# A change to a kernel

A Trainium2 kernel in raw Bass. Each change is traced through the code before it is run; then its result is given, and at the end why.

## The inputs

From the reference program:

~~~python
D_MODEL = 1024
BATCH = 1
SEQ = 512
DEPTH = 1
DEC_BATCH = 8
DEC_SEQ = 8
PAST_LEN = 4096
PAGE_SIZE = 128
RET_HEADS = 4
RET_DK = 128
RET_DV = 128
GLA_HEADS = 4
GLA_DK = 64
GLA_DV = 128
GLA_GATE_RANK = 16
GLA_GATE_NORM = 16.0
CHUNK = 64
ROPE_BASE = 10000.0
N_EXPERTS = 64
TOP_K = 8
N_GROUPS = 8
TOPK_GROUPS = 4
EXPERT_FF = 256
SHARED_FF = 256
ROUTED_SCALE = 2.5
MOE_BLOCK = 128
EPS = 1e-6
RET_QK_W = RET_HEADS * RET_DK
RET_V_W = RET_HEADS * RET_DV
GLA_QK_W = GLA_HEADS * GLA_DK
GLA_V_W = GLA_HEADS * GLA_DV
MIX_W = RET_V_W + GLA_V_W
IN_WIDTHS = (RET_QK_W, RET_QK_W, RET_V_W, RET_V_W,
             GLA_QK_W, GLA_QK_W, GLA_V_W, GLA_V_W, GLA_GATE_RANK)
IN_W = sum(IN_WIDTHS)
IN_SPLITS = tuple(int(s) for s in np.cumsum(IN_WIDTHS)[:-1])
kernel_name = "hybrid_retention_gla_moe_step"
_drawn_inputs = setup_inputs
def setup_inputs(seed: int = 0) -> dict:
    key = jax.random.key(seed)
    ks = jax.random.split(key, 32)
    f32 = jnp.float32
    def nrm(k, shape, scale):
        return jax.random.normal(k, shape, f32) * scale
    L = DEPTH
    D = D_MODEL
    return {
        "x_prompt": nrm(ks[0], (BATCH, SEQ, D), 1.0),
        "x_sample": nrm(ks[1], (DEC_BATCH, DEC_SEQ, D), 1.0),
        "state_ret": nrm(ks[2], (L, DEC_BATCH, RET_HEADS, RET_DK, RET_DV), 0.5),
        "state_gla": nrm(ks[3], (L, DEC_BATCH, GLA_HEADS, GLA_DK, GLA_DV), 1.0),
        "c_prompt": nrm(ks[4], (BATCH, D), 1.0),
        "c_sample": nrm(ks[5], (DEC_BATCH, D), 1.0),
        "w_ada": nrm(ks[6], (L, D, 6 * D), 0.2 * D ** -0.5),
        "b_ada": nrm(ks[7], (L, 6 * D), 0.02),
        "norm_pre_mix": 1.0 + nrm(ks[8], (L, D), 0.05),
        "norm_post_mix": 1.0 + nrm(ks[9], (L, D), 0.05),
        "norm_pre_ffn": 1.0 + nrm(ks[10], (L, D), 0.05),
        "norm_post_ffn": 1.0 + nrm(ks[11], (L, D), 0.05),
        "w_in": nrm(ks[12], (L, D, IN_W), D ** -0.5),
        "gla_gate_up": nrm(ks[13], (L, GLA_GATE_RANK, GLA_QK_W), GLA_GATE_RANK ** -0.5),
        "gla_gate_bias": nrm(ks[14], (L, GLA_QK_W), 0.1),
        "ret_norm_w": 1.0 + nrm(ks[15], (L, RET_HEADS, RET_DV), 0.05),
        "ret_norm_b": nrm(ks[16], (L, RET_HEADS, RET_DV), 0.02),
        "gla_norm_w": 1.0 + nrm(ks[17], (L, GLA_HEADS, GLA_DV), 0.05),
        "w_out": nrm(ks[18], (L, MIX_W, D), MIX_W ** -0.5),
        "w_router": nrm(ks[19], (L, D, N_EXPERTS), D ** -0.5),
        "router_bias": nrm(ks[20], (L, N_EXPERTS), 0.01),
        "w_exp_gate": nrm(ks[21], (L, N_EXPERTS, D, EXPERT_FF), D ** -0.5),
        "w_exp_up": nrm(ks[22], (L, N_EXPERTS, D, EXPERT_FF), D ** -0.5),
        "w_exp_down": nrm(ks[23], (L, N_EXPERTS, EXPERT_FF, D), EXPERT_FF ** -0.5),
        "w_sh_gate": nrm(ks[24], (L, D, SHARED_FF), D ** -0.5),
        "w_sh_up": nrm(ks[25], (L, D, SHARED_FF), D ** -0.5),
        "w_sh_down": nrm(ks[26], (L, SHARED_FF, D), SHARED_FF ** -0.5),
    }
def setup_inputs(seed=0):
    import zlib
    import numpy as np
    out = dict(_drawn_inputs(seed))
    spreads = {}
    factors = {'norm_post_mix': 6.328,
     'norm_pre_ffn': 2.808,
     'norm_post_ffn': 8.0,
     'ret_norm_w': 6.888,
     'ret_norm_b': 8.0,
     'gla_norm_w': 5.802}
    for name, (base, spread) in spreads.items():
        noise = np.random.default_rng([zlib.crc32(name.encode()), seed]).standard_normal(out[name].shape)
        drawn = base * np.exp(spread * noise) if base else spread * noise
        out[name] = jnp.asarray(drawn.astype(out[name].dtype))
    for name, factor in factors.items():
        out[name] = (out[name] * factor).astype(out[name].dtype)
    return out
~~~

## The kernel

This version passes the check below. Parts that the changes do not touch are left out, as marked.

~~~python
import concourse.bass as bass
from concourse import mybir
from concourse.alu_op_type import AluOpType as ALU
from contextlib import ExitStack
import numpy as np
F32 = mybir.dt.float32
F32R = mybir.dt.float32r
BF16 = mybir.dt.bfloat16
I32 = mybir.dt.int32
U32 = mybir.dt.uint32
ACT = mybir.ActivationFunctionType
AX = mybir.AxisListType
P = 128
D = 1024
KT = D // P
SEQ, SB, SS = 512, 8, 8
# ... lines 17 to 19 left out
NT = PT + 1
# ... lines 21 to 32 left out
IN_W = C_GA + RANK
# ... lines 34 to 39 left out
NCOND = 1 + SB
# ... lines 41 to 54 left out
PARTS = ((0, 4), (4, SPLIT))
# ... lines 56 to 138 left out
def hybrid_step(nc, x_prompt, x_sample, state_ret, state_gla, c_prompt, c_sample, w_ada, b_ada, norm_pre_mix,
# ... lines 140 to 143 left out
    with ctx:
# ... lines 145 to 151 left out
        GW = 300
        NG = IN_W // GW
# ... lines 154 to 191 left out
        cond = region(_consts["dret"][0] + D, D, rows=NCOND)
        NC1 = KT // 2
# ... lines 194 to 198 left out
        scale1 = region(_consts["dret_s"][0] + 3 * KT, KT, NCOND)
        shift1 = region(_consts["dret_s"][0] + 3 * KT + KT * NCOND, KT, NCOND)
# ... lines 201 to 206 left out
        condT = sb("condT", [P, KT, NCOND])
# ... lines 208 to 306 left out
        ps = ctx.enter_context(nc.psum_tensor("ps", [P, 8, 512], F32))
        xT_ps = ps[:, 4:6, :].rearrange("p b (q n) -> p (b q) n", n=XQ)[:, :, 0:T]
        s_const = sem("consts_in")
# ... lines 310 to 316 left out
        s_cTs = sem("condT_ready")
        s_mod = sem("mod_psum")
        s_mod_ev = sem("mod_rows_ready")
# ... lines 320 to 329 left out
        s_wlo = sem("w_in_low_ready")
# ... lines 331 to 340 left out
        s_v = sem("vector_step")
# ... lines 342 to 418 left out
        s_kept = sem("slot_info_kept_ready")
        s_idx = sem("gather_index_ready")
        s_xg = [sem("x_rows_in0"), sem("x_rows_in1")]
        s_xt = sem("xT_psum")
        s_xth = sem("xT_high_and_raw_ready")
        s_xtl = sem("xT_low_ready")
        s_ghi = sem("w_gate_up_high_ready")
        s_glo = sem("w_gate_up_low_ready")
        s_gu = sem("gate_up_psum")
        s_si = sem("silu_ready")
        s_act = sem("act_ready")
        s_at = sem("actT_psum")
        s_ath = sem("actT_high_ready")
        s_ate = sem("actT_low_ready")
        s_y = sem("y_psum")
        s_ya = sem("y_rows_ready")
        s_ys = [sem(f"y_rows_out{b}") for b in range(U)]
        s_tick = sem("rows_scattered")
        s_free = sem("y_rows_free")
        s_wt = sem("slot_weight_and_row_ready")
        s_pulse = sem("gpsimd_pulse")
        s_sq = sem("head_squares_ready")
        s_rowtile = sem("row_tile_changed")
        s_yb = [sem(f"rank_rows_in{t}") for t in range(NT)]
        s_add = sem("combined")
        s_q3 = sem("ffn_square_sum")
        s_r3 = sem("ffn_rstd")
        s_fin = sem("out_ready")
        s_out = sem("outputs_stored")
        GS_BANK, GO_BANK = (5, 0), (7, 1)
        D_BANK, END_BANK = 7, 1
        SY_BANK = (0, 2)
        SGU_BANK = (5, 3)
        RT_BANK = (4, 4, 4, 2, 4)
        SHT_BANK = (6, 7, 6, 6, 5)
        GKV_BANK = (6, 6, 6, 6, 6, 5, 5, 5)
        def gla_sample_out(h):
            return ps[h // 2 * NS:(h // 2 + 1) * NS, GO_BANK[h % 2], h * DV:(h + 1) * DV]
        block = ctx.enter_context(nc.Block())
        def tok_rows(a_prompt, a_sample, t):
            return a_prompt[0, t * P:(t + 1) * P, :] if t < PT else a_sample.rearrange("b s d -> (b s) d")
        def last_turn(eng):
            return eng.value_load(tab[0:1, 3, 0:1], min_val=-(-MIN_BLOCKS // U) - 1, max_val=-(-MAX_BLOCKS // U) - 1)
        @block.sync
        def _(sp):
            sp.dma_start(cond[0:1, :], c_prompt[:, :]).then_inc(s_cond, 16)
            sp.dma_start(cond[1:NCOND, :], c_sample[:, :]).then_inc(s_cond, 16)
            sp.dma_start(arena[:, 0:FIRST_W], consts[:, 0:FIRST_W]).then_inc(s_const, 16)
            def load_mod1(c):
# ... lines 468 to 479 stand in the diff
            load_mod1(2)
            sp.wait_ge(s_mod, 1)
            load_mod1(3)
            sp.wait_ge(s_wlo, 1)
            load_win(1)
# ... lines 485 to 496 stand in the diff
            sp.dma_start(s0_ret, state_ret[0].rearrange("b h d v -> d b h v")).then_inc(s_st, 16)
            for c in range(4):
                sp.dma_start(mod2_bias[c * CG:c * CG + 1], b_ada[0:1, 2 * D:6 * D].rearrange("a (g c n) -> a g c n", g=2, c=4)[:, :, c])\
                    .then_inc(s_rows, 16)
            for g, c, w in ((0, 0, norm_post_mix), (1, 0, norm_pre_ffn), (1, 2, norm_post_ffn)):
                for half in range(2):
                    sp.dma_start(mod2[(c + half) * CG:(c + half + 1) * CG, g], w[0:1, half * 512:half * 512 + 512].broadcast_to([CG, 512]))\
                        .then_inc(s_rows, 16)
            def load_mod2(i):
                if i >= 4:
                    sp.wait_ge(s_ada, i - 3)
                g, k = i // KT, i % KT
                sp.dma_start(w_mod2[i % 4].rearrange("p c n -> p (c n)"),
                             w_ada[0, k * P:(k + 1) * P, 2 * D + g * 2 * D:4 * D + g * 2 * D]).then_inc(s_wada[i % 4], 16)
            def store_mod2(g):
                sp.wait_ge(s_fold, NC1 + 1 + g)
                sp.dma_start(mod_rows[g * P:(g + 1) * P, :], mod2[:, g]).then_inc(s_mst, 16)
            mod_row = mod_rows.rearrange("(g c r) n -> g r c n", g=2, c=4)
            mod_all = mod_rows.rearrange("(c r) n -> r c n", c=8)
            def load_w_out(k, n, s):
                sp.dma_start(w_out_buf[:, k:k + n], w_out[0, k * P:(k + n) * P].rearrange("(k p) n -> p k n", p=P)).then_inc(s, 16)
            def store_ret_state(h):
                sp.wait_ge(s_rkve, 2 * h + 2)
                sp.dma_start(ret_s[0, :, h].rearrange("b d v -> d b v"), s0_ret[:, :, h, :]).then_inc(s_out, 16)
            load_mod2(0)
            load_mod2(1)
            for h in range(H):
                sp.dma_start(s0_gla[(h % 2) * GK:(h % 2 + 1) * GK, :, h // 2, :],
                             state_gla[0, :, h].rearrange("b d v -> d b v")).then_inc(s_rows, 16)
            store_ret_state(0)
            sp.wait_ge(s_ro, 2)
            sp.wait_ge(s_rso, 4)
            load_mod2(2)
            for h in range(1, H - 1):
                store_ret_state(h)
            sp.wait_ge(s_ro, H)
            sp.wait_ge(s_rso, 2 * H)
            load_mod2(3)
            sp.wait_ge(s_rste, 1)
            sp.dma_start(ret_p[0, 0].rearrange("h d v -> d h v"), ret_out).then_inc(s_st, 16)
            store_ret_state(H - 1)
            for n, w in enumerate((ret_norm_w, ret_norm_b, gla_norm_w)):
                sp.dma_start(head_w[:, n], w.rearrange("a h v -> a (h v)").broadcast_to([P, RET_W])).then_inc(s_small, 16)
            for i in range(4, 12):
                load_mod2(i)
            sp.wait_ge(s_st, 16 * 2)
            sp.wait_ge(s_gm, NT)
            load_w_out(6, 2, s_wout)
            store_mod2(0)
# ... lines 546 to 633 left out
            with sp.Fori(0, last) as i:
# ... lines 635 to 673 left out
        def _(g):
            steps = [0]
            def step(ins):
                steps[0] += 1
                ins.then_inc(s_g, 1)
                g.wait_ge(s_g, steps[0])
# ... lines 680 to 736 left out
            with g.Fori(1, last) as i:
                turn(i, False)
            turn(last, True)
            g.wait_ge(s_ys[U - 1], 16 * last + 16)
            g.sem_inc(s_tick, 1)
            for n, t in enumerate(LAST_ORDER):
                R = ROWS[t]
                g.wait_ge(s_q3, n + 1)
                inverse_root(rstd[0:R, 3, t:t + 1], ss[0:R, 3, t:t + 1], 1, D, s_r3)
        @block.scalar
        def _(a):
            steps = [0]
            def step(ins):
                steps[0] += 1
                ins.then_inc(s_a, 1)
                a.wait_ge(s_a, steps[0])
            def high_part(g, b):
                a.wait_ge(s_win, 16 * g + 16)
                if not (isinstance(g, int) and g < 2):
                    a.wait_ge(s_pj, g * NT - NT)
                a.activation(w_hi[b][:, :, :], w_in_buf, ACT.Copy).then_inc(s_whi, 1)
            a.sem_inc(s_pj_ev, PT)
            a.sem_inc(s_ya, 1)
            a.wait_ge(s_cond, 32)
            a.activation(cond, cond, ACT.Silu).then_inc(s_silu, 1)
            def square(t):
                R = ROWS[t]
                if t < 2:
                    a.wait_ge(s_x[t], 16)
                elif t < PT:
                    a.wait_ge(s_fx, 16)
                else:
                    a.wait_ge(s_rows, 32)
                if t:
                    a.wait_ge(s_ss, t)
                a.activation(square_junk[0:R], x_tile[t][0:R], ACT.Square, accum_out=ss[0:R, 0, t:t + 1]).then_inc(s_ss, 1)
            def xT_first_half(t):
                R = ROWS[t]
                a.wait_ge(s_tr, 2 * t + 1)
                a.activation(xT[:, 0:4, t * P:t * P + R], ps[:, 2 * (t % 2)].rearrange("p (k r) -> p k r", k=4)[:, :, 0:R],
                             ACT.Copy).then_inc(s_hT, 1)
            def mod1_rows(c):
                a.wait_ge(s_mod, c + 1)
                if c >= 2:
                    a.wait_ge(s_mod_T, c - 1)
                a.activation(mod1[c % 2], ps[:, 5 + c % 2], ACT.Copy).then_inc(s_mod_ev, 1)
            def hT_high_part(c):
                a.wait_ge(s_fold, c + 1)
                if c == 0:
                    a.wait_ge(s_hT, NT)
# ... lines 787 to 806 stand in the diff
                    a.activation(proj[0:ROWS[t], t, bass.ds(g * GW, GW)], ps[0:ROWS[t], t, 0:GW],
                                 ACT.Copy).then_inc(s_pj_ev, 1)
            high_part(1, 1)
            projected(0)
            with a.Fori(1, NG // 2) as i:
                for b in range(2):
                    high_part(i * 2 + b, b)
                    projected(i * 2 + (b - 1))
            projected(NG - 1)
            for t in range(NT):
                R = ROWS[t]
                for half in range(2):
                    a.wait_ge(s_rtr, 2 * t + half + 1)
                    a.activation(qkT[:, half:2 * H:2, t * P:t * P + R],
                                 ps[:, (2 * t + half) % 4].rearrange("p (k r) -> p k r", k=4)[:, :, 0:R],
                                 ACT.Copy).then_inc(s_qkT, 1)
            def decays(t):
                R = ROWS[t]
                a.wait_ge(s_gx, t + 1)
                if t:
                    a.wait_ge(s_gm, t)
                e, d, end = ex[0:R], ps[0:R, D_BANK], ps[:, END_BANK]
                a.activation(e[:, 0], d[:, 0:GK_W], ACT.Exp).then_inc(s_gxe, 1)
                a.activation(e[:, 1], d[:, 0:GK_W], ACT.Exp, scale=-1.0).then_inc(s_gxe, 1)
                a.activation(e[:, 2], d[:, GK_W:2 * GK_W], ACT.Exp).then_inc(s_gxe, 1)
                a.activation(e[:, 3], end[0:R, 0:GK_W], ACT.Exp).then_inc(s_gxe, 1)
                nc_, to = (2, dec[:, :, 2 * t:2 * t + 2]) if t < PT else (SB, dec_s)
                a.activation(to, end[:, GK_W:GK_W + nc_ * HP].rearrange("p (h c) -> p h c", h=HP), ACT.Exp).then_inc(s_gxe, 1)
            a.wait_ge(s_ze, 3)
            parts = ((softplus[:, 0:PT], z_buf[:, 0:PT]), (softplus[0:NS, PT], z_buf[0:NS, PT]))
            for to, z in parts:
                step(a.activation(to, z, ACT.Abs))
            for to, z in parts:
                step(a.activation(to, to, ACT.Exp, scale=-1.0))
            for to, z in parts:
                a.activation(to, to, ACT.Ln, bias=1.0).then_inc(s_l, 1)
            for h in range(H):
                if h:
                    decays(2 * h - 2)
                a.wait_ge(s_ro, h + 1)
                a.activation(proj[:, 0:PT, C_RQ + h * DV:C_RQ + (h + 1) * DV],
                             ps[:, 6].rearrange("p (t v) -> p t v", t=PT), ACT.Copy).then_inc(s_roe, 1)
                if 0 < h < H - 1:
                    decays(2 * h - 1)
            a.wait_ge(s_rst, 1)
            a.activation(ret_out, ps[:, 0].rearrange("p (h v) -> p h v", h=H), ACT.Copy).then_inc(s_rste, 1)
            def gla_T(t):
                R = ROWS[t]
                for n in range(2):
# ... lines 856 to 865 left out
            def heads_scaled(t):
                a.wait_ge(s_nr, t + 1)
                for n, at in enumerate((C_RQ, C_GO)):
                    for h in range(H):
                        cols = slice(at + h * DV, at + (h + 1) * DV)
# ... lines 871 to 985 left out
            def gate_up_high(j, b, part, turns):
# ... lines 987 to 989 left out
                ks = slice(*PARTS[part])
                a.activation(gu_hi[b % RING][:, :, ks], w_gu[b % U][:, :, ks], ACT.Copy).then_inc(s_ghi, 1)
# ... lines 992 to 1020 left out
                for b in range(U):
                    if not is_last or b + 1 < U:
                        silu(i * U + (b + 1), b + 1)
                    if not is_last or b + 2 < U:
                        x_high(i * U + (b + 2), b + 2)
                        gate_up_high(i * U + (b + 2), b + 2, 1, i + ((b + 2) // U + 1))
                    if not is_last or b + 1 < U:
                        down_high(i * U + (b + 1), b + 1, i + ((b + 1) // U + 1))
                        act_T_high(i * U + (b + 1), b + 1)
                    a.wait_ge(s_y, i * U + (b + 1))
                    a.wait_ge(s_wt, i * (2 * U) + (2 * b + 2))
                    a.wait_ge(s_free, i * U + (b + 1))
                    a.activation(y_rows[0:T, b % 2].rearrange("p (c n) -> p c n", c=2), ps[0:T, 2:4], ACT.Copy,
                                 scale=slot_w[0:T, b:b + 1]).then_inc(s_ya, 1)
                    if not is_last or b + 3 < U:
                        gate_up_high(i * U + (b + 3), b + 3, 0, i + ((b + 3) // U + 1))
            last = last_turn(a)
            with a.Fori(0, last) as i:
                turn(i, False)
            turn(last, True)
            for n, t in enumerate(LAST_ORDER):
                R = ROWS[t]
                a.wait_ge(s_add, 2 * NT + n + 1)
                a.activation(sq2[0:R], ranks_high[t][0:R, 0], ACT.Square, accum_out=ss[0:R, 3, t:t + 1]).then_inc(s_q3, 1)
                a.wait_ge(s_q3, n + 1)
        @block.vector
        def _(v):
            steps = [0]
            def step(ins):
                steps[0] += 1
                ins.then_inc(s_v, 1)
                v.wait_ge(s_v, steps[0])
            def mark(ins, s, k):
                ins.then_inc(s, 1)
                v.wait_ge(s, k)
            def x_scaled(t):
                R = ROWS[t]
                v.wait_ge(s_rs, t + 1)
                v.tensor_scalar(x_tile[t][0:R], x_tile[t][0:R], rstd[0:R, 0, t:t + 1], None, ALU.mult).then_inc(s_h, 1)
            def xT_second_half(t):
                R = ROWS[t]
                v.wait_ge(s_tr, 2 * t + 2)
                v.tensor_copy(xT[:, 4:8, t * P:t * P + R],
                              ps[:, 2 * (t % 2) + 1].rearrange("p (k r) -> p k r", k=4)[:, :, 0:R]).then_inc(s_hTl, 1)
            def mod1_fold(c):
                ks = slice(2 * c, 2 * c + 2)
                cols = ps[:, 7, P + c * 4 * NCOND:P + (c + 1) * 4 * NCOND].rearrange("p (a k c) -> p a k c", a=2, k=2)
                def wide(n):
                    return first_rows[:, n, ks].unsqueeze(2).broadcast_to([P, 2, NCOND])
                v.wait_ge(s_mod_T, c + 1)
# ... lines 1071 to 1084 stand in the diff
                h4 = h.rearrange("p k (b s) -> p k b s", b=SB)
                by_token = [a[:, ks, 1:NCOND].unsqueeze(3).broadcast_to([P, 2, SB, SS]) for a in (scale1, shift1)]
                step(v.tensor_tensor(h4, h4, by_token[0], ALU.mult))
                step(v.tensor_tensor(h4, h4, by_token[1], ALU.add))
                step(v.tensor_copy(hT_sample[:, ks, 0:NS], h))
                v.tensor_tensor(hT_sample[:, ks, NS:2 * NS], h, hT_sample[:, ks, 0:NS].bitcast(F32), ALU.subtract).then_inc(s_hTl, 1)
            def low_part(g, b):
                v.wait_ge(s_whi, g + 1)
                v.tensor_tensor(w_lo[b][:, :, :], w_in_buf, w_hi[b][:, :, :].bitcast(F32), ALU.subtract).then_inc(s_wlo, 1)
            def sample_projected(g):
                v.wait_ge(s_pj, g * NT + NT)
                to = proj[0:NS, PT, bass.ds(g * GW, GW)]
                v.tensor_copy(to, ps[0:NS, PT, 0:GW]).then_inc(s_pjh, 1)
                v.wait_ge(s_pjh, g + 1)
                v.tensor_tensor(to, to, ps[NS:2 * NS, PT, 0:GW], ALU.add).then_inc(s_pjs, 1)
            v.sem_inc(s_pjs, 1)
            step(v.memset(condT_wide, 0.0))
            v.wait_ge(s_cT, 1)
            v.tensor_copy(condT_wide[:, :, 0:NCOND], ps[:, 7, 0:KT * NCOND].rearrange("p (k c) -> p k c", k=KT)).then_inc(s_cTs, 1)
            step(v.tensor_copy(condT[:, :, :], ps[:, 7, 0:KT * NCOND].rearrange("p (k c) -> p k c", k=KT)))
            x_scaled(0)
            x_scaled(1)
            for t in range(2, NT):
                xT_second_half(t - 2)
                x_scaled(t)
            xT_second_half(PT - 1)
            xT_second_half(PT)
# ... lines 1112 to 1122 stand in the diff
                first, last = slice(0, 2 * CG), slice(2 * CG, P)
                step(v.scalar_tensor_tensor(out=mod2[first, g], in0=ps[first, MOD2_BANK], scalar=float(g), in1=mod2[first, g], op0=ALU.add, op1=ALU.mult))
                if g == 0:
                    mark(v.tensor_copy(mod2[last, g], ps[last, MOD2_BANK]), s_fold, NC1 + 1)
                else:
                    mark(v.scalar_tensor_tensor(out=mod2[last, g], in0=ps[last, MOD2_BANK], scalar=0.0, in1=mod2[last, g], op0=ALU.add, op1=ALU.mult), s_fold, NC1 + 2)
            def rotate(t):
                R = ROWS[t]
                qk = proj[0:R, t, 0:2 * RET_W].rearrange("p (h c d) -> p h c d", h=2 * H, c=2)
                lo, hi = qk[:, :, 0], qk[:, :, 1]
                c = K("cos", R)[:, t * 64:(t + 1) * 64].unsqueeze(1).broadcast_to([R, 2 * H, 64])
                s = K("sin", R)[:, t * 64:(t + 1) * 64].unsqueeze(1).broadcast_to([R, 2 * H, 64])
                r4 = [rot[0:R, n].rearrange("p (h d) -> p h d", h=2 * H) for n in range(4)]
                for n, (x, f) in enumerate(((lo, c), (hi, s), (lo, s), (hi, c))):
                    step(v.tensor_tensor(r4[n], x, f, ALU.mult))
                step(v.tensor_tensor(lo, r4[0], r4[1], ALU.subtract))
                mark(v.tensor_tensor(hi, r4[2], r4[3], ALU.add), s_rot, t + 1)
            with v.Fori(0, 2) as i:
# ... lines 1141 to 1146 stand in the diff
                if g - 6 < NT:
                    v.wait_ge(s_pj_ev, (1 + (2 * RET_W - 1) // GW + 1) * PT)
                    v.wait_ge(s_pjs, 1 + (2 * RET_W - 1) // GW + 1)
                    rotate(g - 6)
            for g in range(NG - 2, NG):
                sample_projected(g)
            v.wait_ge(s_pj_ev, (NG + 1) * PT)
            v.wait_ge(s_pjs, NG + 1)
            v.wait_ge(s_small, 16 * 4)
            for t in range(NT):
                R = ROWS[t]
                v.wait_ge(s_rtr, 2 * t + 2)
                kk = proj[0:R, t, C_RK:C_RK + RET_W].rearrange("p (h d) -> p h d", h=H)
                kp = K("kpow", R)[:, t * H:(t + 1) * H].unsqueeze(2).broadcast_to([R, H, DK])
                mark(v.tensor_tensor(kk, kk, kp, ALU.mult), s_ks, t + 1)
            v.wait_ge(s_gat, 1)
            step(v.tensor_copy(gaT[:, 0:SEQ], ps[0:RANK, 7, 0:SEQ]))
            mark(v.tensor_copy(gaT[:, SEQ:N], ps[0:RANK, 6, 0:NS]), s_gate, 1)
            def gate_logits():
                bias = gate_bias[:, :].unsqueeze(1).broadcast_to([P, 2, GK_W])
                for n in range(2):
                    v.wait_ge(s_z, n + 1)
                    v.tensor_tensor(z_buf[:, 2 * n:2 * n + 2], ps[:, 6 + n].rearrange("p (t k) -> p t k", t=2), bias, ALU.add).then_inc(s_ze, 1)
                v.wait_ge(s_z, 3)
                v.tensor_tensor(z_buf[0:NS, PT], ps[0:NS, END_BANK, 0:GK_W], gate_bias[0:NS, :], ALU.add).then_inc(s_ze, 1)
            def log_gates():
                v.wait_ge(s_l, 2)
                for part in ((slice(0, P), slice(0, PT)), (slice(0, NS), PT)):
                    v.scalar_tensor_tensor(out=ls_buf[part], in0=z_buf[part], scalar=0.0, in1=softplus[part],
                                           op0=ALU.min, op1=ALU.subtract).then_inc(s_ls, 1)
            def gate_qk(t):
                R = ROWS[t]
                v.wait_ge(s_gxe, 5 * (t + 1))
                q, k = proj[0:R, t, C_GQ:C_GQ + GK_W], proj[0:R, t, C_GK:C_GK + GK_W]
                sc = GK ** -0.5
                step(v.scalar_tensor_tensor(out=gated[t][0:R, 0], in0=q, scalar=sc, in1=ex[0:R, 2], op0=ALU.mult, op1=ALU.mult))
                step(v.tensor_tensor(gated[t][0:R, 1], k, ex[0:R, 3], ALU.mult))
                step(v.scalar_tensor_tensor(out=q, in0=q, scalar=sc, in1=ex[0:R, 0], op0=ALU.mult, op1=ALU.mult))
                mark(v.tensor_tensor(k, k, ex[0:R, 1], ALU.mult), s_gm, t + 1)
            for h in range(H):
                for J in range(PT):
                    n = SEQ - J * P
                    v.wait_ge(s_sc, PT * h + J + 1)
                    if J == 0 and h >= 2:
                        v.wait_ge(s_ro, h - 1)
                    mark(v.tensor_tensor(pr[:, h % 2, PR_OFF[J]:PR_OFF[J] + n], ps[:, 4 + J % 2, 0:n],
                                         K("dret")[:, h * SEQ:h * SEQ + n], ALU.mult), s_p, PT * h + J + 1)
                if h == 0:
                    gate_logits()
# ... lines 1196 to 1256 left out
            def state_step(i):
                h, half = i // 2, i % 2
                rows, hp = slice((h % 2) * GK, (h % 2 + 1) * GK), h // 2
# ... lines 1260 to 1315 left out
            def residual(t):
# ... lines 1317 to 1326 left out
                else:
                    for half in range(2):
                        c = slice(half * 512, half * 512 + 512)
# ... lines 1330 to 1345 left out
            def shared_act(t):
                R = ROWS[t]
                v.wait_ge(s_ssi, t + 1)
                up = slice(0, P) if t < PT else slice(NS, 2 * NS)
# ... lines 1350 to 1471 left out
            def gate_up_low(j, b, part):
                v.wait_ge(s_ghi, j * 2 + (part + 1))
                ks = slice(*PARTS[part])
                v.tensor_tensor(gu_lo[b % U][:, :, ks], w_gu[b % U][:, :, ks], gu_hi[b % RING][:, :, ks].bitcast(F32),
# ... lines 1476 to 1516 left out
                        row_and_weight(i * U + (b + 1), (b + 1) % U)
                    if not is_last or b + AHEAD < U:
                        slot_info(i * U + (b + AHEAD), (b + AHEAD) % U)
                    if not is_last or b + 3 < U:
                        gate_up_low(i * U + (b + 3), b + 3, 0)
                    if is_last:
                        for t in ((), (0,), (1, 2), (3, 4))[b]:
                            low_ranks(t)
            def low_ranks(t):
                R, y = ROWS[t], ranks_low[t][0:ROWS[t]]
                v.wait_ge(s_yb[t], 16)
                step(v.tensor_tensor(y[:, 0:2], y[:, 0:2], y[:, 2:4], ALU.add))
                mark(v.tensor_tensor(ffn_sum[t][0:R], y[:, 0], y[:, 1], ALU.add), s_add, t + 1)
            def middle_ranks(t, done):
                R, y, to = ROWS[t], ranks_mid[t][0:ROWS[t]], ffn_sum[t][0:ROWS[t]]
                step(v.tensor_tensor(to, to, shared[0:R, t], ALU.add))
                v.wait_ge(s_yb[t], 32)
                step(v.tensor_tensor(y[:, 0], y[:, 0], y[:, 1], ALU.add))
                mark(v.tensor_tensor(to, to, y[:, 0], ALU.add), s_add, done)
            def high_ranks(n, t):
                R, y = ROWS[t], ranks_high[t][0:ROWS[t]]
                v.wait_ge(s_yb[t], 48)
                step(v.tensor_tensor(y[:, 0], y[:, 0], y[:, 1], ALU.add))
                mark(v.tensor_tensor(y[:, 0], y[:, 0], ffn_sum[t][0:R], ALU.add), s_add, 2 * NT + n + 1)
            def normalised(n, t):
                R, y = ROWS[t], ranks_high[t][0:ROWS[t]]
                v.wait_ge(s_r3, n + 1)
                step(v.scalar_tensor_tensor(out=y[:, 1], in0=y[:, 0], scalar=rstd[0:R, 3, t:t + 1], in1=bcg2[t // PT][0:R],
                                            op0=ALU.mult, op1=ALU.mult))
                v.wait_ge(s_fx, 48)
                mark(v.tensor_tensor(y[:, 1], y[:, 1], x1[0:R, t], ALU.add), s_fin, n + 1)
            last = last_turn(v)
            with v.Fori(0, last) as i:
                turn(i, False)
            turn(last, True)
            v.wait_ge(s_bcg, 16 * (SB + 1 + SB + 2))
            for n, t in enumerate(LAST_ORDER):
                middle_ranks(t, NT + n + 1)
            high_ranks(0, LAST_ORDER[0])
            for n, t in enumerate(LAST_ORDER):
                if n + 1 < NT:
                    high_ranks(n + 1, LAST_ORDER[n + 1])
                normalised(n, t)
        @block.tensor
        def _(pe):
            pe.wait_ge(s_const, 16)
            pe.wait_ge(s_silu, 1)
            for k in range(KT):
                o = pe.transpose(ps[:, 7, k * NCOND:(k + 1) * NCOND], cond[:, k * P:(k + 1) * P], ident[0:NCOND, 0:NCOND])
            o.then_inc(s_cT, 1)
# ... lines 1567 to 1573 stand in the diff
                if c >= 2:
                    pe.wait_ge(s_mod_ev, c - 1)
                for k in range(KT):
                    q = k % 4
                    o = pe.matmul(ps[q * CG:(q + 1) * CG, 5 + c % 2], condT_wide[:, k, :], w_mod1[c % 3][:, k], start=(k < 4), stop=(k >= 4))
                o.then_inc(s_mod, 1)
            def mod1_columns(c):
                pe.wait_ge(s_mod_ev, c + 1)
                for m in range(4):
                    at = P + (c * 4 + m) * NCOND
                    o = pe.matmul(ps[:, 7, at:at + NCOND], mod1[c % 2][:, m * P:(m + 1) * P], K("sum4")[:, 0:NCOND], start=True, stop=True)
                o.then_inc(s_mod_T, 1)
            def transpose_rows(src, t, banks, done, free, ahead, base=0):
                R = ROWS[t]
                for half in range(2):
                    n = 2 * t + half
                    if n >= ahead:
                        pe.wait_ge(free, base + n - ahead + 1)
                    for k in range(4):
                        kk = 4 * half + k
                        o = pe.transpose(ps[:, banks + n % ahead, k * P:k * P + R], src(kk), ident[0:R, 0:R])
                    o.then_inc(done, 1)
            def x_tile_transposed(t):
                R = ROWS[t]
                pe.wait_ge(s_h, t + 1)
                for half in range(2):
                    if t >= 2:
                        pe.wait_ge((s_hT, s_hTl)[half], t - 1)
                    for k in range(4):
# ... lines 1603 to 1610 stand in the diff
                        cols = slice(t * P, (t + 1) * P)
                        for n, (x, w) in enumerate(((hT_hi, w_hi[0]), (hT_hi, w_lo[0]), (hT_lo, w_hi[0]))):
                            o = pe.matmul(ps[:, t, 0:GW], x[:, k, cols], w[:, k], start=(k == 0 and n == 0), stop=(k == KT - 1 and n == 2))
                        if k == KT - 1:
                            o.then_inc(s_pj, 1)
# ... lines 1616 to 1622 stand in the diff
                    pe.wait_ge(s_pjs, g + 1)
                    for k in range(KT):
                        for n, w in enumerate((w_hi[b], w_lo[b])):
                            o = pe.matmul(ps[:, t, 0:GW], hT_sample[:, k], w[:, k], start=(k == 0 and n == 0), stop=(k == KT - 1 and n == 1))
                    o.then_inc(s_pj, 1)
                    return
                pe.wait_ge(s_pj_ev, g * PT + (t + 1))
                cols = slice(t * P, t * P + ROWS[t])
                for k in range(KT):
                    for n, (x, w) in enumerate(((hT_hi, w_hi[b]), (hT_hi, w_lo[b]), (hT_lo, w_hi[b]))):
# ... lines 1633 to 1657 stand in the diff
            with pe.Fori(1, NG // 2) as i:
                for b in range(2):
                    pe.wait_ge(s_wlo, 2 * i + b + 1)
                    for t in range(NT):
                        project(2 * i + b, b, t)
            mod_pieces = [0]
            def mod_piece():
                i = mod_pieces[0]
                mod_pieces[0] += 1
                g, k = i // KT, i % KT
                pe.wait_ge(s_wada[i % 4], 16 * (i // 4 + 2))
                if i == KT:
                    pe.wait_ge(s_fold, NC1 + 1)
                for c in range(4):
                    o = pe.matmul(ps[c * CG:c * CG + NCOND, MOD2_BANK], condT[:, k, :], w_mod2[i % 4][:, c], start=(k == 0), stop=False)
                o.then_inc(s_ada, 1)
                if k == KT - 1:
                    pe.wait_ge(s_rows, 16 * (12 + H))
                    for c in range(4):
                        o = pe.matmul(ps[c * CG:c * CG + NCOND, MOD2_BANK], K("selp")[c * CG:c * CG + 1, 0:NCOND], mod2_bias[c * CG:c * CG + 1, g],
                                      start=False, stop=True)
                    o.then_inc(s_mod, 1)
            pe.wait_ge(s_const, 32)
            pe.wait_ge(s_pj_ev, (NG + 1) * PT)
            pe.wait_ge(s_pjs, NG + 1)
            for t in range(NT):
                pe.wait_ge(s_rot, t + 1)
                transpose_rows(lambda k: proj[0:ROWS[t], t, k * P:(k + 1) * P], t, 0, s_rtr, s_qkT, 4)
            for t in range(NT):
                bank, at = (7, t * P) if t < PT else (6, 0)
                o = pe.transpose(ps[0:RANK, bank, at:at + ROWS[t]], proj[0:ROWS[t], t, C_GA:C_GA + RANK], ident[0:ROWS[t], 0:ROWS[t]])
            o.then_inc(s_gat, 1)
            pe.wait_ge(s_qkT, 2 * NT)
            pe.wait_ge(s_ks, NT)
            def gate_products():
                pe.wait_ge(s_gate, 1)
                for t in range(NT):
                    bank, at = (6 + t // 2, t % 2 * GK_W) if t < PT else (END_BANK, 0)
                    o = pe.matmul(ps[0:ROWS[t], bank, at:at + GK_W], gaT[:, t * P:t * P + ROWS[t]], gate_up[:, :], start=True, stop=True)
                    if t % 2 or t == PT:
                        o.then_inc(s_z, 1)
            def decay_products(t):
                R = ROWS[t]
                sfx = "" if t < PT else "_s"
                if t:
                    pe.wait_ge(s_gxe, 5 * t)
                else:
                    pe.wait_ge(s_ls, 2)
                d, end, ls = ps[0:R, D_BANK], ps[:, END_BANK], ls_buf[0:R, t]
# ... lines 1707 to 1714 left out
            for h in range(H):
# ... lines 1716 to 1757 left out
                for half in range(2):
                    if half and 0 < h < H - 1:
                        decay_products(2 * h - 1)
                    if h == H - 1:
                        idle_products(2, 5, 512)
# ... lines 1763 to 1766 left out
            idle_products(2, 5, 512)
# ... lines 1768 to 1788 left out
            for t in range(NT):
# ... lines 1790 to 1794 left out
                for h in range(H):
                    rows, hp = slice((h % 2) * GK, (h % 2 + 1) * GK), h // 2
                    o = pe.matmul(ps[0:R, GS_BANK[h % 2], h * P:h * P + R], glT[rows, 1, hp, 0:R], glT[rows, 0, hp, 0:R], start=True, stop=True)
                o.then_inc(s_gs, 1)
                if t < PT:
                    if t:
                        pe.wait_ge(s_sg, 2 * t)
                    for c in range(2):
                        crow = slice(c * CH, (c + 1) * CH)
# ... lines 1804 to 1827 left out
                if t == PT:
# ... lines 1829 to 1832 left out
                    for b in range(SB):
                        for h in range(H):
                            rows, hp = slice((h % 2) * GK, (h % 2 + 1) * GK), h // 2
# ... lines 1836 to 1839 left out
                for h in range(H):
                    rows, hp = slice((h % 2) * GK, (h % 2 + 1) * GK), h // 2
# ... lines 1842 to 1853 left out
            def out_half(t, half):
                if half == 0:
                    pe.wait_ge(s_mte, 2 * t + 2)
                    if t == 1:
                        pe.wait_ge(s_fold, NC1 + 2)
# ... lines 1859 to 2074 left out
            with pe.Fori(0, last) as i:
# ... lines 2076 to 2107 left out
~~~

## The check

Each version is built for the chip and then run in the instruction-level simulator with its race detector on. The run must end, and the outputs must be finite and agree with the reference within bounds. A version can fail by a data race, a semaphore race, a deadlock, NaN or inf, wrong values, a read of memory that it has not written, or a refusal by the build. The simulator fills memory that was never written with NaN and refuses most reads of bytes that still belong to an earlier tile.

## Change 1, to the kernel above

~~~diff
--- before.py
+++ after.py
@@ -468,12 +468,12 @@
                 sp.dma_start(w_mod1[c % 3].rearrange("p k n -> p (k n)"), w_ada_first[c]).then_inc(s_wada[c], 16)
             def load_win(g):
                 sp.dma_start(w_in_buf, win[:, :, bass.ds(g * GW, GW)]).then_inc(s_win, 16)
+            load_mod1(0)
             for t in range(2):
                 sp.dma_start(x_tile[t], tok_rows(x_prompt, x_sample, t)).then_inc(s_x[t], 16)
             sp.dma_start(x_pair, x_prompt[0, 2 * P:4 * P, :].rearrange("(t p) d -> p t d", p=P)).then_inc(s_fx, 16)
             sp.dma_start(x_tile[PT][0:NS], tok_rows(x_prompt, x_sample, PT)).then_inc(s_rows, 16)
             sp.dma_start(first_rows.rearrange("p a k -> p (a k)"), norm_pre_mix[:, :]).then_inc(s_rows, 16)
-            load_mod1(0)
             win = w_in[0].rearrange("(k p) n -> p k n", p=P)
             load_win(0)
             load_mod1(1)
@@ -485,12 +485,14 @@
             sp.wait_ge(s_ss, NT)
             sp.wait_ge(s_hT, NT + KT)
             sp.wait_ge(s_hTl, NT + 2 * NC1)
+            sp.wait_ge(s_wlo, 2)
+            load_win(2)
             sp.dma_start(arena[:, FIRST_W:CONST_W], consts[:, FIRST_W:CONST_W]).then_inc(s_const, 16)
             sp.dma_start(gate_up[:, :], gla_gate_up[0]).then_inc(s_small, 16)
             sp.dma_start(gate_bias[:, :], gla_gate_bias[0:1, :].broadcast_to([P, GK_W])).then_inc(s_small, 16)
             sp.dma_start(w_router_buf[:, :, :], w_router[0].rearrange("(p k) e -> p k e", k=KT)).then_inc(s_small, 16)
             sp.dma_start(r_bias[:, :], router_bias[0:1, :].broadcast_to([P, E])).then_inc(s_small, 16)
-            with sp.Fori(2, NG) as g:
+            with sp.Fori(3, NG) as g:
                 sp.wait_ge(s_wlo, g)
                 load_win(g)
             sp.wait_ge(s_pj, NG * NT)
@@ -787,20 +789,22 @@
                     a.wait_ge(s_hTl, NT)
                 for k in (2 * c, 2 * c + 1):
                     a.activation(hT_hi[:, k, 0:SEQ], xT[:, k, 0:SEQ], ACT.Identity, scale=scale1[:, k, 0:1], bias=shift1[:, k, 0:1]).then_inc(s_hT, 1)
+            mod1_rows(0)
             square(0)
             square(1)
+            xT_first_half(0)
             square(2)
-            xT_first_half(0)
             square(3)
             xT_first_half(1)
             square(4)
             for t in range(2, NT):
                 xT_first_half(t)
             for c in range(NC1):
-                mod1_rows(c)
-                hT_high_part(c)
                 if c == 0:
                     high_part(0, 0)
+                else:
+                    mod1_rows(c)
+                hT_high_part(c)
             def projected(g):
                 for t in range(PT):
                     a.wait_ge(s_pj, g * NT + (t + 1))
@@ -1071,14 +1075,15 @@
                 step(v.tensor_tensor(scale1[:, ks], cols[:, 1], wide(1), ALU.add))
                 step(v.tensor_tensor(shift1[:, ks], cols[:, 0], wide(0), ALU.add))
                 mark(v.scalar_tensor_tensor(out=scale1[:, ks], in0=scale1[:, ks], scalar=1.0, in1=wide(2), op0=ALU.add, op1=ALU.mult), s_fold, c + 1)
-            def hT_low_part(c):
-                ks = slice(2 * c, 2 * c + 2)
+            def hT_whole_part(c):
                 if c == 0:
                     v.wait_ge(s_hT, NT)
                     v.wait_ge(s_hTl, NT)
                 for k in (2 * c, 2 * c + 1):
                     o = v.tensor_scalar(hT_full[:, k], xT[:, k, 0:SEQ], scale1[:, k, 0:1], shift1[:, k, 0:1], ALU.mult, ALU.add)
                 step(o)
+            def hT_low_part(c):
+                ks = slice(2 * c, 2 * c + 2)
                 v.wait_ge(s_hT, NT + 2 * c + 2)
                 v.tensor_tensor(hT_lo[:, ks], hT_full[:, ks], hT_hi[:, ks, 0:SEQ].bitcast(F32), ALU.subtract).then_inc(s_hTl, 1)
                 h = xT[:, ks, SEQ:N]
@@ -1112,11 +1117,11 @@
             v.wait_ge(s_rows, 32)
             for c in range(NC1):
                 mod1_fold(c)
-                hT_low_part(c)
+                hT_whole_part(c)
                 if c == 0:
                     low_part(0, 0)
+                hT_low_part(c)
             low_part(1, 1)
-            v.wait_ge(s_const, 32)
             def mod_fold(g):
                 v.wait_ge(s_mod, NC1 + g + 1)
                 v.wait_ge(s_rows, 16 * (12 + H))
@@ -1141,6 +1146,7 @@
                 for b in range(2):
                     sample_projected(i * 2 + b)
                     low_part(i * 2 + (b + 2), b)
+            v.wait_ge(s_const, 32)
             for g in range(6, NG):
                 sample_projected(g - 2)
                 low_part(g, g % 2)
@@ -1567,7 +1573,7 @@
             def idle_products(n, bank, width=FIRST_W):
                 for _ in range(n):
                     pe.matmul(ps[:, bank, 0:width], ident, arena[:, 0:width], start=True, stop=True)
-            idle_products(5, 6)
+            idle_products(4, 6)
             pe.wait_ge(s_cTs, 1)
             def mod1_product(c):
                 pe.wait_ge(s_wada[c], 16)
@@ -1603,8 +1609,8 @@
                         kk = 4 * half + k
                         o = pe.transpose(ps[:, 2 * (t % 2) + half, k * P:k * P + R], x_tile[t][0:R, kk * P:(kk + 1) * P], ident[0:R, 0:R])
                     o.then_inc(s_tr, 1)
-            def project_first(c):
-                for k in (2 * c, 2 * c + 1):
+            def project_first(c, ks):
+                for k in ks:
                     pe.wait_ge(s_hT, NT + 2 * c + 2)
                     pe.wait_ge(s_hTl, NT + 2 * c + 1)
                     for t in range(PT):
@@ -1616,7 +1622,7 @@
                     pe.wait_ge(s_hTl, NT + 2 * c + 2)
                     for n, w in enumerate((w_hi[0], w_lo[0])):
                         o = pe.matmul(ps[:, PT, 0:GW], hT_sample[:, k], w[:, k], start=(k == 0 and n == 0), stop=(k == KT - 1 and n == 1))
-                if c == NC1 - 1:
+                if k == KT - 1:
                     o.then_inc(s_pj, 1)
             def project(g, b, t):
                 if t == PT:
@@ -1633,25 +1639,26 @@
                         o = pe.matmul(ps[0:ROWS[t], t, 0:GW], x[:, k, cols], w[:, k],
                                       start=(k == 0 and n == 0), stop=(k == KT - 1 and n == 2))
                 o.then_inc(s_pj, 1)
-            for t in range(NT):
-                x_tile_transposed(t)
-                if t < 2:
-                    idle_products((2, 5)[t], 6)
             mod1_product(0)
             idle_products(1, 6)
             mod1_columns(0)
-            idle_products(8, 6)
+            for t in range(NT):
+                idle_products((2, 2, 4, 1, 1)[t], 6)
+                x_tile_transposed(t)
+            idle_products(6, 6)
+            pe.wait_ge(s_wlo, 1)
+            project_first(0, (0,))
             mod1_product(1)
-            pe.wait_ge(s_wlo, 1)
+            project_first(0, (1,))
             mod1_columns(1)
-            project_first(0)
             mod1_product(2)
+            project_first(1, (2,))
             mod1_columns(2)
-            project_first(1)
             mod1_product(3)
+            project_first(1, (3,))
             mod1_columns(3)
-            project_first(2)
-            project_first(3)
+            project_first(2, (4, 5))
+            project_first(3, (6, 7))
             pe.wait_ge(s_wlo, 2)
             for t in range(NT):
                 project(1, 1, t)
~~~

### Trace

1. The hunks in order.
- H1, Sync: `load_mod1(0)` moves ahead of the x loads (`w_mod1[0]`, `s_wada[0]`).
- H2, Sync: `load_win(2)` is peeled off behind `s_wlo >= 2`; the loop becomes `Fori(3, NG)` (`w_in_buf`, `s_win`, `s_const`).
- H3, ScalarE: `mod1_rows(0)` comes first; `xT_first_half(0)` precedes `square(2)`; `high_part(0, 0)` precedes `hT_high_part(0)` (bank 5, `mod1[0]`, `s_mod_ev`, `s_ss`, `s_hT`, `w_hi[0]`).
- H4, VectorE: `hT_low_part` is split into `hT_whole_part` and `hT_low_part`.
- H5 and H6, VectorE: `low_part(0, 0)` goes between the two halves; `wait_ge(s_const, 32)` moves behind `Fori(0, 2)`.
- H7, PE: first idle count 5 to 4, bank 6.
- H8 and H9, PE: `project_first` takes `ks`; the last `s_pj` increment hangs on `k == KT - 1`.
- H10, PE: `mod1_product(0)` and `mod1_columns(0)` precede the x transposes; single-k `project_first` calls interleave with the mod products (banks 0 to 7).

2. Does the start form a cycle? KT = 8, NC1 = 4, NT = 5. ScalarE: Silu, then `mod1_rows(0)` waits `s_mod >= 1`. PE: cond transposes (`s_cT`), wait `s_cTs`, which VectorE raises before `x_scaled(0)`, then `mod1_product(0)` on `s_wada[0]`, issued by Sync with no wait in front. `s_mod` = 1, `s_mod_ev` = 1, `s_mod_T` = 1. None of these links needs a square.

3. Bank 7 read against PE write. VectorE reads `ps[:, 7, 0:72]` twice: into `condT_wide` with `.then_inc(s_cTs, 1)`, then `step(v.tensor_copy(condT[:, :, :], ...))`, which raises only `s_v`. `mod1_columns(0)` writes `ps[:, 7, 128:164]`, all 128 partitions. In the old order PE had passed `pe.wait_ge(s_h, t + 1)` first, and `x_scaled(0)` follows the `step` wait on the `condT` copy, so that copy was complete. In the new order PE's waits before `mod1_columns(0)` are `s_const`, `s_silu`, `s_cTs >= 1`, `s_wada[0]`, `s_mod_ev >= 1`. `s_cTs` covers the first copy only. `s_mod_ev` comes from ScalarE, which has waited on `s_cond` and `s_mod` alone. No wait links the second copy to the matmuls. The bytes are disjoint, 0:72 against 128:164, but the Trainium skill, PSUM — Partial Sum Buffer, states that two engines on one bank and quadrant collide even at different addresses. The pair is unordered on every schedule.

4. `mod1[0]` written earlier. `mod1_rows(0)` now writes it before the squares and the x transposes. Its allocation lies in left-out lines, as do those of `xT`, `x_tile` and `square_junk`; any overlap cannot be read off. Bank 5: written by `mod1_product(0)`, read after `s_mod >= 1`, rewritten at c = 2 behind `s_mod_ev >= 1`, which orders it.

5. x transposes after H3. `xT_first_half(0)` waits `s_tr >= 1`, needing `s_h >= 1`, `s_rs >= 1`, hence `square(0)`, already issued. `xT_first_half(1)` needs `square(1)`; t = 2 needs `s_h >= 3` from `square(2)` and `s_hT >= 1`, `s_hTl >= 1`, given earlier. The GpSimd lines that raise `s_rs` are left out. `s_ss` still counts 1 to 5 in order and `s_hT` 1 to 5.

6. c = 0 on ScalarE and VectorE. `high_part(0, 0)` waits `s_win >= 16`; `load_win(0)` is issued before any Sync wait. `s_whi` = 1. VectorE: `mod1_fold(0)` has `s_mod_T` = 1, `s_fold` = 1; `hT_whole_part(0)` waits `s_hT >= 5`, `s_hTl >= 5`; `low_part(0, 0)` gives `s_wlo` = 1; `hT_low_part(0)` waits `s_hT >= 7`, given by `hT_high_part(0)` after `s_fold >= 1`. `hT_full` is fenced by `step(o)` as before. `w_hi[0]` and `w_lo[0]` are written slightly earlier; their placement is left out.

7. PE chain for c >= 1. `project_first(0, (0,))` waits `s_hT >= 7`, `s_hTl >= 6`, then 7: met by step 6. `mod1_product(1)` gives `s_mod` = 2, `mod1_rows(1)` gives `s_mod_ev` = 2, `mod1_columns(1)` gives `s_mod_T` = 2. `mod1_product(2)`, then `project_first(1, (2,))` waits `s_hT >= 9`, `s_hTl >= 8`, 9: these need `mod1_fold(1)` and `hT_high_part(1)`, which sits before `mod1_rows(2)` on ScalarE. `mod1_columns(2)` waits `s_mod_ev >= 3`; `mod1_rows(2)` needs `s_mod >= 3`, `s_mod_T >= 1`. `mod1_product(3)` waits `s_mod_ev >= 2` and `s_wada[3]`, issued after `s_mod >= 1`. Last trips wait `s_hT` 11 and 13, `s_hTl` up to 13 = NT + 2·NC1. Every wait has an earlier producer.

8. Bank 7 again, columns against folds. `mod1_columns(1)` follows `s_hTl >= 7`, after `mod1_fold(0)` finished its reads. `mod1_columns(2)` follows `s_hTl >= 9`, after `mod1_fold(1)`. `mod1_columns(3)` writes columns 236:272; PE has seen only `s_hT >= 9` and `s_hTl >= 9`. It also waits `s_mod_ev >= 4`; ScalarE issues `mod1_rows(3)` after `hT_high_part(2)`, which waits `s_fold >= 3`, the `mark` after both stepped reads of `cols`. That closes it. For c = 0 no such chain reaches the `condT` copy, so step 3 stands alone.

9. Bank 6 and accumulation. The last idle products precede `mod1_product(1)`, and ScalarE first reads bank 6 after `s_mod >= 2`. `project_first` accumulates in banks 0 to 4; the interleaved `start=True` matmuls hit banks 5, 6, 7, leaving those bits alone. Banks 0 to 3 are rewritten after `s_hT >= 7` and `s_hTl >= 6`, past all xT evacuations.

10. `s_pj`. After each call `k` keeps the last value: 0, 1, 2, 3, 5, 7. Only the final call increments, giving 4 + 1 = 5 = NT for group 0.

11. `w_in_buf` and `s_win`. `load_win(2)` waits `s_wlo >= 2`: `low_part(1, 1)` done, itself after `s_whi >= 2`. `low_part(1, 1)` has no `s_const` wait in front. The loop runs g = 3 onward with `s_wlo >= g`; each load is issued after the previous was consumed, so one transfer is in flight on `s_win`.

12. The moved `s_const` wait. It had to move since the second constants load now follows `s_wlo >= 2`, yet `Fori(0, 2)` needs only `s_pj` and `s_whi`. Its body reads PSUM, `proj`, `w_in_buf`, `w_hi`, no constants. `rotate` reads `K("cos")` after the wait. The constants overwrite `cond`, `scale1`, `shift1` behind the unchanged waits `s_ss`, `s_hT >= 13`, `s_hTl >= 13`. The first constants load completed long before, so 32 is unambiguous.

13. Weighing. No deadlock appears and counts agree. The one fault the printed lines show is step 3: the `condT` copy reading bank 7 and `mod1_columns(0)` writing bank 7, with the `s_h` wait that ordered them now behind the matmuls. It is met early and on every schedule by an ordering-based detector. It could go unreported only if disjoint columns are not counted or a conflict needs real overlap in time. The forecast is a data race as a PSUM bank conflict.

Verdict before the run: it fails with a data race (chance of passing: 30 in 100).

### Result

The version failed with a data race.

~~~text
PsumBankConflict: PSUM bank conflict (core 0): PE WRITE(ps) and the earlier DVE READ(ps) both use PSUM bank 7, partitions 0-31, and nothing orders them: the earlier instruction is DVE instruction #3 and engine PE is only synchronized with DVE instructions through #2.
Prior Instruction I-1634 : DVE TensorCopy out=[dt.float32@condT_set:[[72, 128], [1, 72]]] in=[dt.float32@ps_set+3584:[[4096, 128], [1, 72]]]  update:S[vector_step]++1
Current Instruction I-3598 :  PE Matmult wait:S[mod_rows_ready]>=1 out=[dt.float32@ps_set+3712:[[4096, 128], [1, 9]]] in=[dt.float32@arena_set+256:[[51056, 128], [1, 9]], dt.float32@arena_set+28448:[[51056, 128], [1, 128]]] start_tensor_calc=True stop_tensor_calc=True tile_size=(128, 128) tile_position=(0, 0) 
~~~

## Trying a fix

Step 3 found this. DVE instruction #3 is the `condT` copy; `s_cTs` orders PE only through #2, the `condT_wide` copy; the matmul with `S[mod_rows_ready]>=1` is `mod1_columns(0)`. Making the `s_cTs` copy last covers both bank 7 reads without a new count.

~~~diff
--- before.py
+++ after.py
@@ -1106,6 +1106,6 @@
             step(v.memset(condT_wide, 0.0))
             v.wait_ge(s_cT, 1)
+            step(v.tensor_copy(condT[:, :, :], ps[:, 7, 0:KT * NCOND].rearrange("p (k c) -> p k c", k=KT)))
             v.tensor_copy(condT_wide[:, :, 0:NCOND], ps[:, 7, 0:KT * NCOND].rearrange("p (k c) -> p k c", k=KT)).then_inc(s_cTs, 1)
-            step(v.tensor_copy(condT[:, :, :], ps[:, 7, 0:KT * NCOND].rearrange("p (k c) -> p k c", k=KT)))
             x_scaled(0)
             x_scaled(1)
~~~

VectorE now waits for the `condT` copy before it issues the copy that raises `s_cTs`, so `pe.wait_ge(s_cTs, 1)` orders both reads before `mod1_columns(0)`. The counts of `s_v` and `s_cTs` stay, and no cycle arises. Later bank 7 pairs are ordered by steps 7 and 8. The remaining risk is in left-out placements: the earlier writes of `mod1[0]`, `w_hi[0]` and `w_lo[0]` might overlap something still read. A pass is more likely than not. Chance of passing: 77 in 100.

The patched version passed the check.

The run confirms that the order now supplied satisfies the check, which reported no second fault; the patched version was not run on a chip. The swap cures the fault and undoes no part of the change. It gives up one overlap: `mod1_product(0)`, which needs only `condT_wide`, now also waits for the `condT` copy. The earlier writes of `mod1[0]`, `w_hi[0]` and `w_lo[0]` ran without objection, but no run tested them alone.

## Why change 1 failed

The rule is in the Trainium skill, PSUM — Partial Sum Buffer: two engines must not use one bank and quadrant unordered, even at disjoint columns. Before the change, `x_tile_transposed` with its `pe.wait_ge(s_h, t + 1)` came first, and `x_scaled` was issued behind the `step` wait on the `condT` copy. On a chip an overlap raises `PSUM_COLLISION` and can corrupt `condT`; no wait in the changed version rules that overlap out (not run).

The trace in hindsight. Step 3 decided it. One claim in step 12 is false: the `s_const` wait did not have to move. Sync's waits before the second constants load (`s_ss`, `s_hT >= 13`, `s_hTl >= 13`, `s_wlo >= 2`) are all met by the end of `low_part(1, 1)`, which stood ahead of the old wait, so the old place would only have stalled VectorE. The message settles the doubt of step 13: disjoint columns are counted, and a missing order suffices. Steps 4, 5 and 6 rested on left-out lines (placement of `mod1[0]`, `w_hi[0]`, `w_lo[0]`; the GpSimd source of `s_rs`), and so did step 12 for what the constants overwrite. The patched version keeps those moves and passes, so the simulator objects to none of them.

To carry over. When a matmul is moved earlier on PE, list the waits it no longer stands behind and check that every ScalarE or VectorE access to the same PSUM bank and quadrant is still ordered before or after the matmul. The order may be direct or run through a chain of waits, as it does for the `condT` copy in the patch; disjoint columns do not replace it.
